# A change to a kernel

A Trainium2 kernel in Tile. Each change is traced through the code before it is run; then its result is given, and at the end why.

## The inputs

From the reference program:

~~~python
D_MODEL = 2048
BATCH = 1
SEQ = 512
DEPTH = 1
DEC_BATCH = 8
DEC_SEQ = 1
PAST_LEN = 4096
PAGE_SIZE = 128
MIX_WIDTH = D_MODEL
DN_WIDTH = MIX_WIDTH // 2
DN_HEADS = 8
DN_HEAD_DIM = DN_WIDTH // DN_HEADS
CONV_W = 4
CHUNK = 64
POOL_WIDTH = MIX_WIDTH - DN_WIDTH
POOL_WINDOWS = (2, 4, 8, 16)
N_POOL_GROUPS = len(POOL_WINDOWS)
POOL_GROUP = POOL_WIDTH // N_POOL_GROUPS
POOL_BUF = max(POOL_WINDOWS) - 1
D_FF = -(-8 * D_MODEL // (3 * 256)) * 256
IN_COLS = 4 * DN_WIDTH + 2 * DN_HEADS + POOL_WIDTH
EPS = 1e-6
kernel_name = "hymba_gdn_pool_decoder_step"
_drawn_inputs = setup_inputs
def setup_inputs(seed: int = 0) -> dict:
    key = jax.random.key(seed)
    ks = jax.random.split(key, 20)
    f32 = jnp.float32
    def nrm(k, shape, scale):
        return jax.random.normal(k, shape, f32) * scale
    x_prompt = nrm(ks[0], (BATCH, SEQ, D_MODEL), 1.0)
    x_sample = nrm(ks[1], (DEC_BATCH, DEC_SEQ, D_MODEL), 1.0)
    state_delta = nrm(ks[2], (DEPTH, DEC_BATCH, DN_HEADS, DN_HEAD_DIM, DN_HEAD_DIM), DN_HEAD_DIM ** -0.5)
    state_conv = nrm(ks[3], (DEPTH, DEC_BATCH, CONV_W - 1, 3 * DN_WIDTH), 1.0)
    state_pool = nrm(ks[4], (DEPTH, DEC_BATCH, POOL_BUF, POOL_WIDTH), 1.0)
    norm_mix = 1.0 + nrm(ks[5], (DEPTH, D_MODEL), 0.02)
    w_in = nrm(ks[6], (DEPTH, D_MODEL, IN_COLS), D_MODEL ** -0.5)
    conv_w = nrm(ks[7], (DEPTH, CONV_W, 3 * DN_WIDTH), CONV_W ** -0.5)
    a_log = jnp.log(jax.random.uniform(ks[8], (DEPTH, DN_HEADS), f32, 1.0, 16.0))
    dt = jnp.exp(jax.random.uniform(ks[9], (DEPTH, DN_HEADS), f32, math.log(1e-3), math.log(1e-1)))
    dt_bias = dt + jnp.log(-jnp.expm1(-dt))
    dn_norm = 1.0 + nrm(ks[10], (DEPTH, DN_HEAD_DIM), 0.02)
    w_pool = nrm(ks[11], (DEPTH, N_POOL_GROUPS, POOL_GROUP, POOL_GROUP), POOL_GROUP ** -0.5)
    pool_scale = 1.0 + nrm(ks[12], (DEPTH, POOL_WIDTH), 0.1)
    w_out = nrm(ks[13], (DEPTH, MIX_WIDTH, D_MODEL), (2 * DEPTH * MIX_WIDTH) ** -0.5)
    norm_ffn = 1.0 + nrm(ks[14], (DEPTH, D_MODEL), 0.02)
    w_gate_up = nrm(ks[15], (DEPTH, D_MODEL, 2 * D_FF), D_MODEL ** -0.5)
    w_down = nrm(ks[16], (DEPTH, D_FF, D_MODEL), (2 * DEPTH * D_FF) ** -0.5)
    norm_final = 1.0 + nrm(ks[17], (D_MODEL,), 0.02)
    return {"x_prompt": x_prompt, "x_sample": x_sample,
            "state_delta": state_delta, "state_conv": state_conv, "state_pool": state_pool,
            "norm_mix": norm_mix, "w_in": w_in, "conv_w": conv_w, "a_log": a_log,
            "dt_bias": dt_bias, "dn_norm": dn_norm, "w_pool": w_pool, "pool_scale": pool_scale,
            "w_out": w_out, "norm_ffn": norm_ffn, "w_gate_up": w_gate_up, "w_down": w_down,
            "norm_final": norm_final}
def setup_inputs(seed=0):
    import zlib
    import numpy as np
    out = dict(_drawn_inputs(seed))
    spreads = {}
    factors = {'dn_norm': 8.0, 'norm_ffn': 5.457, 'norm_final': 2.816}
    for name, (base, spread) in spreads.items():
        noise = np.random.default_rng([zlib.crc32(name.encode()), seed]).standard_normal(out[name].shape)
        drawn = base * np.exp(spread * noise) if base else spread * noise
        out[name] = __import__('jax').numpy.asarray(drawn.astype(out[name].dtype))
    for name, factor in factors.items():
        out[name] = (out[name] * factor).astype(out[name].dtype)
    return out
~~~

## The kernel

This version passes the check below. Parts that the changes do not touch are left out, as marked.

~~~python
from contextlib import ExitStack
import concourse.bass as bass
import concourse.tile as tile
from concourse import mybir
from concourse._compat import with_exitstack
from concourse.masks import make_identity
F32 = mybir.dt.float32
F32R = mybir.dt.float32r
I32 = mybir.dt.int32
AF = mybir.ActivationFunctionType
ALU = mybir.AluOpType
AX = mybir.AxisListType
PSUM = bass.MemoryType.PSUM
DRAM = bass.MemoryType.DRAM
P = 128
D = 2048
KT = D // P
NB = 8
SEQ = 512
NTOK = NB + SEQ
H = 8
# ... lines 22 to 26 left out
CHUNKS = ((0, 264), (264, 520))
HALF = NTOK // 2
FP = FT // 2
SIZES = (7, 7, 8)
HG = 8
BUFS = {
# ... lines 33 to 35 left out
SKEW = 3
AHEAD = 2000
class Weave:
    def __init__(self):
        self.tracks, self.wait, self.now = ([], []), [0, 0], 0
    def add(self, task, track=0, delay=0):
        self.tracks[track].append((task, self.now + delay))
    def step(self):
        self.now += 1
        for i, tasks in enumerate(self.tracks):
            self.wait[i] -= 1
            while tasks and self.wait[i] <= 0 and self.now >= tasks[0][1]:
                n = next(tasks[0][0], None)
                if n is None:
                    tasks.pop(0)
                else:
                    self.wait[i] = n
# ... lines 53 to 56 left out
def decoder_kernel(ctx, tc, x_prompt, x_sample, state_delta, state_conv, state_pool, norm_mix, w_in,
# ... lines 58 to 61 left out
    te, act, dve, pool, sp = nc.tensor, nc.scalar, nc.vector, nc.gpsimd, nc.sync
    const = ctx.enter_context(tc.tile_pool(name="const", bufs=1))
    dram = ctx.enter_context(tc.tile_pool(name="dram", bufs=1, space=DRAM))
    ps_mm = ctx.enter_context(tc.tile_pool(name="ps_mm", bufs=3, space=PSUM))
    ps_dn = ctx.enter_context(tc.tile_pool(name="ps_dn", bufs=5, space=PSUM))
    wpl = ctx.enter_context(tc.tile_pool(name="wpl", bufs=3))
    xs_ = ExitStack()
    xpl = xs_.enter_context(tc.tile_pool(name="xpl", bufs=1))
    mpl = ctx.enter_context(tc.tile_pool(name="mpl", bufs=1, side="right"))
    c1s = ExitStack()
    c1 = c1s.enter_context(tc.tile_pool(name="c1", bufs=1, side="right"))
    def pst():
        return ps_dn.tile([P, 512], F32, tag="dn", name="dn")
    ident = const.tile([P, P], F32, name="ident")
# ... lines 76 to 101 left out
    xh = xpl.tile([P, KT, NTOK], F32R, name="xh")
    xl = xpl.tile([P, KT, NTOK], F32R, name="xl")
    mixa = mpl.tile([P, 8, NTOK], F32, name="mixa")
    mixb = mpl.tile([P, 8, NTOK], F32, name="mixb")
    mix = [mixa[:, k, :] for k in range(8)] + [mixb[:, k, :] for k in range(8)]
    xhk = [xh[:, k, :] for k in range(KT)]
    xlk = [xl[:, k, :] for k in range(KT)]
    xs_d = dram.tile([KT, P, NTOK], F32, name="xs_d")
    h_d = dram.tile([KT, P, NTOK], F32, name="h_d")
    a_d = dram.tile([FP, P, 8, HALF], F32, name="a_d")
    weave = Weave()
    def granule(view, k0, n, mcols, parts=None):
        raw = wpl.tile([P, HG * P], F32, tag="raw", name="raw")
        hi = wpl.tile([P, HG * P], F32R, tag="hi", name="hi")
        lo = wpl.tile([P, HG * P], F32R, tag="lo", name="lo")
        f = n * mcols
        def load():
            sp.dma_start(raw[:, :f].rearrange("p (k c) -> p k c", k=n), view[:, k0:k0 + n, :])
        def cut(eng):
            if eng is act:
                act.copy(hi[:, :f], raw[:, :f])
            else:
                dve.tensor_tensor(lo[:, :f], raw[:, :f], hi[:, :f].bitcast(F32), op=ALU.subtract)
        if parts is None:
            with tc.high_priority(offset=AHEAD):
                load()
                cut(act)
                cut(dve)
        else:
            parts.append((load, cut))
        return (hi[:, :f].rearrange("p (k c) -> p k c", k=n),
                lo[:, :f].rearrange("p (k c) -> p k c", k=n))
    def weights(view, K, parts=None):
        ng = -(-K // HG)
        sizes = [K // ng + (1 if i < K % ng else 0) for i in range(ng)]
        out = []
        k0 = 0
        for n in sizes:
            hi, lo = granule(view, k0, n, P, parts)
            for j in range(n):
                out.append((hi[:, j, :], lo[:, j, :]))
            k0 += n
        return out
    def accumulators():
        return [ps_mm.tile([P, c1 - c0], F32, tag="mm", name="mm") for c0, c1 in CHUNKS]
    def step(acc, w, hi, lo, ci, k):
        c0, c1 = CHUNKS[ci]
        wh, wl = w[k]
# ... lines 150 to 165 stand in the diff
                step(acc, w, hi, lo, 1, i - skew)
                if i < K + skew - 1:
                    weave.step()
        finish(1)
        weave.step()
    def split(hi, lo, src):
        act.copy(hi, src)
        dve.tensor_tensor(lo, src, hi.bitcast(F32), op=ALU.subtract)
    def part(hk, half, k0=0, k1=8):
        return (mixa, mixb)[hk][:, k0:k1, HALF * half:HALF * half + HALF]
    def subtract(dst, a, b, eng=dve):
        n = dst.shape[1]
        for r in (slice(0, n // 2), slice(n // 2, n)):
            eng.tensor_tensor(dst[:, r, :], a[:, r, :], b[:, r, :], op=ALU.subtract)
    def mixed(k0, k1):
        b11, t1, b21, b22 = (part(hk, half, k0, k1) for hk in range(2) for half in range(2))
        subtract(b22, b22, t1)
        subtract(b21, b21, b22)
        subtract(t1, b22, b11, pool)
    def pow_mhalf(out, src):
        n = src.shape[0]
        pool.tensor_tensor(out, src, mhalf[:n, :src.shape[1]], op=ALU.pow)
# ... lines 188 to 194 left out
    def win_view(c0):
        return w_in[0].rearrange("(k p) c -> p k c", p=P)[:, :, c0:c0 + P]
    prm = const.tile([P, 160], F32, name="prm")
    wba_raw = c1.tile([P, KT, 16], F32, name="wba_raw")
    wba = c1.tile([P, KT, 32], F32R, name="wba")
    adt = c1.tile([P, 2 * H], F32, name="adt")
    def cw(i, t):
        return prm[:, i * 24 + t:i * 24 + t + 1]
    def nmix(k):
        return prm[:, 96 + k:97 + k]
    def nffn(k):
        return prm[:, 112 + k:113 + k]
    def nfin(k):
        return prm[:, 128 + k:129 + k]
# ... lines 209 to 214 stand in the diff
        ss0 = ph0.tile([P, 10], F32, name="ss0", bufs=1)
        rs0 = ph0.tile([P, 8], F32, name="rs0", bufs=1)
        rb = ph0.tile([P, NTOK], F32, name="rb", bufs=1)
        sel = ph0.tile([P, NB], F32, name="sel", bufs=1)
        xts = [ph0.tile([P, D if ti else P], F32, name=f"xt{ti}", bufs=1) for ti in range(5)]
        def span(ti):
# ... lines 221 to 227 stand in the diff
                dve.scalar_tensor_tensor(sq, src, 1.0, src, op0=ALU.mult, op1=ALU.mult, accum_out=out)
        def roots(ti, parts=1):
            s, r = ss0[:, 2 * ti:2 * ti + 1], rs0[:, ti:ti + 1]
            if parts == 2:
                dve.tensor_tensor(s, s, ss0[:, 2 * ti + 1:2 * ti + 2], op=ALU.add)
            dve.tensor_scalar(s, s, 1.0 / D, EPS, op0=ALU.mult, op1=ALU.add)
            pow_mhalf(r, s)
        def spread(ti):
            dg = ph0.tile([P, P], F32, name="dg")
            dve.tensor_scalar(dg, ident, rs0[:, ti:ti + 1], None, op0=ALU.mult)
# ... lines 238 to 284 stand in the diff
        sp.dma_start(adt[:, 0:H], a_log[0:1, :].broadcast_to([P, H]))
        sp.dma_start(adt[:, H:2 * H], dt_bias[0:1, :].broadcast_to([P, H]))
        pool.affine_select(out=sel, in_=ones[:, 0:NB], compare_op=ALU.is_ge, fill=0.0, base=0,
# ... lines 288 to 435 stand in the diff
    HB = H * NB
    u_d = dram.tile([HB, P], F32, name="u_d")
    kns = const.tile([P, H, NB], F32, name="kns")
    sgb = const.tile([P, 2, H, NB], F32, name="sgb")
    with ExitStack() as p1:
        p1.enter_context(tc.manual_schedule(engines={mybir.EngineType.PE}))
# ... lines 442 to 448 stand in the diff
            def take(n):
                for x in tiles:
                    if x[1] + n <= x[0].shape[1]:
                        x[1] += n
                        return x[0][:, x[1] - n:x[1]]
                raise ValueError(n)
            return take
        gcs = gt.tile([P, NCH, H], F32, name="gcs")
        negc = gt.tile([P, NCH, H], F32, name="negc")
        edec = gt.tile([P, NCH, H], F32, name="edec")
        egl = gt.tile([P, NCH, H], F32, name="egl")
        btok = gt.tile([P, 5, H], F32, name="btok")
        gcr_d = dram.tile([H, SEQ], F32, name="gcr_d")
        def gates():
            take = scratch("aq", "g3")
            bas = d1tile("s0", [32, NTOK], "bas")
            for c0, c1 in CHUNKS:
                pa = pst()[:32, :c1 - c0]
                for k in range(KT):
                    te.matmul(pa, wba[:, k, :], xh[:, k, c0:c1], start=(k == 0), stop=False)
                    te.matmul(pa, wba[:, k, :], xl[:, k, c0:c1], start=False, stop=(k == KT - 1))
                    if k % 4 == 3:
                        yield 1
                dve.tensor_copy(bas[:, c0:c1], pa)
            yield 2
            pt = pst()
            for c in range(NCH):
                te.transpose(pt[:, 32 * c:32 * c + 32], bas[:, NB + P * c:NB + P * (c + 1)], ident[:32, :32])
            pt2 = pst()
            te.transpose(pt2[:NB, 0:32], bas[:, 0:NB], ident[:32, :32])
            bt2 = take(160).rearrange("p (c j) -> p c j", c=5)
            dve.memset(bt2[:, 4, :], 0.0)
            dve.tensor_copy(bt2[:, 0:4, :], pt[:, 0:128].rearrange("p (c j) -> p c j", c=4))
# ... lines 482 to 484 left out
            al, db = adt[:, 0:H], adt[:, H:2 * H]
            eb = take(5 * H).rearrange("p (c h) -> p c h", c=5)
# ... lines 487 to 490 left out
            ax = take(5 * H).rearrange("p (c h) -> p c h", c=5)
# ... lines 492 to 511 left out
            dve.scalar_tensor_tensor(gtok, ax, -1.0, al.rearrange("p (o h) -> p o h", o=1).broadcast_to([P, 5, H]),
# ... lines 513 to 526 left out
            for c in range(NCH):
                te.matmul(pr[:H, P * c:P * (c + 1)], gtok[:, c, :], triu, start=True, stop=True)
            gr = d1tile("vs", [H, SEQ], "gr")
            dve.tensor_copy(gr, pr[:H, :])
            sp.dma_start(gcr_d, gr)
            es = take(2 * H)[:NB].rearrange("p (a h) -> p a h", a=2)
            act.activation(es[:, 0, :], gtok[:NB, 4, :], AF.Exp)
            dve.tensor_copy(es[:, 1, :], btok[:NB, 4, :])
            ds_ = take(2 * H * NB)[:NB].rearrange("p (a b) -> p a b", b=NB)
            dve.tensor_tensor(ds_, es.rearrange("p a (h o) -> p (a h) o", o=1).broadcast_to([NB, 2 * H, NB]),
                              ident[:NB, :NB].rearrange("p (o b) -> p o b", o=1).broadcast_to([NB, 2 * H, NB]),
                              op=ALU.mult)
            yield 4
            pe_ = pst()
            te.matmul(pe_[:, 0:128], ones[:NB, :], ds_.rearrange("p a b -> p (a b)"), start=True, stop=True)
# ... lines 542 to 548 stand in the diff
        kqs = gt.tile([P, H, NB, 2], F32, name="kqs")
        vsm = gt.tile([P, H, NB], F32, name="vsm")
        rcnt = gt.tile([P, 4, 16], F32, name="rcnt")
        def load_rows(rows, tags):
            out = []
            r0 = 0
            for tag in tags:
                n = min(rows.shape[0] - r0, SEQ)
                if n < P:
                    nt = d1tile(tag, [P, P], "nt")
                    sp.dma_start(nt[:n, :], rows[r0:r0 + n, :])
                    out.append((r0, [nt[:n, :]]))
                else:
                    n = n // P * P
                    nt = d1tile(tag, [P, NCH, P], "nt")
                    sp.dma_start(nt[:, :n // P, :], rows[r0:r0 + n, :].rearrange("(j p) c -> p j c", p=P))
# ... lines 565 to 567 left out
        def turned(dst, pieces):
            for r0, tiles in pieces:
                pt = pst()
                n = 0
                for t in tiles:
                    m = t.shape[0]
                    te.transpose(pt[:, n:n + m], t, ident[:m, :m])
                    n += m
                dve.tensor_copy(dst[:, r0:r0 + n], pt[:, :n])
                yield 1
        def states():
# ... lines 579 to 585 left out
            for i in range(3):
                wv = prm[:, i * 24:(i + 1) * 24].rearrange("p (t o) -> p t o", o=1).broadcast_to([P, 24, NB])
# ... lines 588 to 608 left out
                dve.tensor_scalar(rcnt[:, gi, :], itf, float(2 << gi), None, op0=ALU.mult)
            sp.dma_start(nc_sample[0, :, 0:2, :], state_conv[0, :, 1:3, :])
            sp.dma_start(np_sample[0, :, 0:14, :], state_pool[0, :, 1:15, :])
        utfs = []
        for i in range(2):
            ut = gt.tile([P, 2, NCH, P], F32, name=f"utf{i}")
            pool.memset(ut, 0.0)
            utfs.append(ut)
        sck = gt.tile([P, H, 3, NCH], F32, name="sck")
        nd_d = dram.tile([H, 4, NCH, 32, 32], F32, name="nd_d")
        ud_d = dram.tile([H, 4, 2, NCH, 32, 32], F32, name="ud_d")
        def v3(a):
            return a.rearrange("p (c j) -> p c j", c=NCH)
        def bc3(a):
# ... lines 623 to 643 stand in the diff
                dve.scalar_tensor_tensor(y, ext[:, i:i + SEQ], cw(i, t), y, op0=ALU.mult, op1=ALU.add)
            act.activation(out, y, AF.Silu)
            pool.tensor_copy(ccp[:, :, t], ext[:, SEQ:SEQ + 3])
        def decay(h):
            gcb = d1tile("g3", [P, SEQ], "gcb")
            sp.dma_start(gcb, gcr_d[h:h + 1, :].broadcast_to([P, SEQ]))
            dm = d1tile("g3", [P, SEQ], "dm")
            for c in range(NCH):
                dve.scalar_tensor_tensor(dm[:, ck(c)], gcb[:, ck(c)], gcs[:, c, h:h + 1], mneg,
                                         op0=ALU.subtract, op1=ALU.min)
            act.activation(dm, dm, AF.Exp)
            return gcb, dm
        def squares(src, ss):
            junk = d1tile("junk", [P, P], "junk")
            for c in range(NCH):
                act.activation(junk, src[:, ck(c)], AF.Square, accum_out=ss[:, c:c + 1])
        def keys(h):
            kT, nn = mixb[:, h % 4, 0:SEQ], mixb[:, 4 + h % 4, 0:SEQ]
            kd = kds[h] = d1tile("kd", [P, SEQ], "kd")
# ... lines 663 to 667 left out
            for c in range(NCH):
                te.transpose(ktp[:, ck(c)], kT[:, ck(c)], ident)
# ... lines 670 to 807 left out
        def sample_norms():
# ... lines 809 to 817 left out
            kk, qq = kqs[:, :, :, 0], kqs[:, :, :, 1]
            sq = take(192).rearrange("p (a h b) -> p a h b", a=3, h=H)
# ... lines 820 to 877 left out
        def conv_out():
            for half in range(2):
                pt = pst()
# ... lines 881 to 887 left out
            pt = pst()
# ... lines 889 to 892 left out
        def z_tile(h):
            w = weights(win_view(3072 + h * P), KT)
            def evict(ci, c0, c1, acc):
                act.activation(mix[h][:, c0:c1], acc, AF.Silu)
            product(w, xhk, xlk, evict)
        wpv = w_pool[0].rearrange("g (k p) c -> p g k c", p=P)
        def pool_tile(t, operands):
# ... lines 900 to 904 left out
            def evict(ci, c0, c1, acc):
                if ci == 0:
                    act.copy(pe0[:, 15:15 + 256], acc[:, NB:264])
                    act.copy(pcs[:, :, t], acc[:, 0:NB])
                else:
                    act.copy(pe0[:, 15 + 256:15 + 512], acc)
# ... lines 911 to 914 left out
            while d < win:
                lo = 15 - (win - 2 * d)
# ... lines 917 to 922 left out
            dve.scalar_tensor_tensor(pw[:, NB:NTOK], cur[:, 15:527], 1.0 / win, pe0[:, 15:527],
                                     op0=ALU.mult, op1=ALU.subtract)
            dve.tensor_tensor(pw[:, 0:NB], spv[:, :, t], pcs[:, :, t], op=ALU.add)
            dve.scalar_tensor_tensor(pw[:, 0:NB], pw[:, 0:NB], 1.0 / win, pcs[:, :, t],
                                     op0=ALU.mult, op1=ALU.subtract)
            hi, lo = operands(t)
            split(hi, lo, pw)
        def pool_mix(gi, dh, dl):
            hi, lo = granule(wpv[:, gi], 0, 2, 256)
            yield 1
            for mo in range(2):
                w = [(hi[:, k, mo * P:(mo + 1) * P], lo[:, k, mo * P:(mo + 1) * P]) for k in range(2)]
                m = 8 + 2 * gi + mo
                for ci, (c0, c1) in enumerate(CHUNKS):
                    acc = {ci: pst()[:, :c1 - c0]}
                    for k in range(2):
                        step(acc, w, dh, dl, ci, k)
                    with tc.high_priority(offset=AHEAD):
                        act.activation(mix[m][:, c0:c1], acc[ci], AF.Copy, scale=pscale(m - 8))
                    yield 1
        def pool_out():
            pt = pst()
            te.transpose(pt[:64, 0:P], pcs.rearrange("p b t -> p (b t)"), ident)
            st = d1tile("st", [P, P], "st")
            dve.tensor_copy(st[:64, :], pt[:64, 0:P])
# ... lines 948 to 950 left out
            pt = pst()
            te.transpose(pt[:120, 0:P], pcp.rearrange("p j t -> p (j t)"), ident)
            st = d1tile("st", [P, P], "st")
            dve.tensor_copy(st[:120, :], pt[:120, 0:P])
            sp.dma_start(np_prompt[0, 0].rearrange("j (t p) -> (j t) p", p=P), st[:120, :])
        def qv_tiles(h):
            utf = utfs[h % 2].rearrange("p a c j -> p (a c) j")
            for q in range(4):
                r = slice(32 * q, 32 * q + 32)
                sp.dma_start(utf[r, :, r], ud_d[h, q].rearrange("a c s j -> s (a c) j"))
            qT = d1tile("s0", [P, SEQ], "qT")
            qkv_tile(0, h, qT)
            vT = d1tile("s2", [P, SEQ], "vT")
            qkv_tile(2, h, vT)
            weave.add(delta(h, qT, vT), 0, 1)
        kds = {}
# ... lines 967 to 973 stand in the diff
                weave.add(keys(h), 1, 16)
            weave.add(eliminate(b), 1)
            for h in range(4 * b, 4 * b + 4):
                z_tile(h)
            for h in range(4 * b, 4 * b + 4):
                qv_tiles(h)
        weave.add(conv_out())
        weave.add(sample_norms())
        for h in range(H):
            weave.add(sample_product(h))
        weave.add(sample_out())
        splits = {}
        def operands(t):
            gi = t // 2
            if gi not in splits:
                tags = ("ext", "ext") if gi == 3 else (("aq", "vs"), ("qts", "xt_"))[gi % 2]
# ... lines 990 to 999 left out
        subtract(part(0, 1), part(0, 1), part(0, 0))
        for k in order[:14]:
            split(xhk[k], xlk[k], mix[k])
        w = weights(w_out[0].rearrange("(k p) c -> p k c", p=P)[:, :, 8 * P:9 * P], KT)
        acc_out = [ps_mm.tile([P, HALF], F32, tag="mm", name="mm") for _ in range(3)]
        def step_out(i, half):
            k = order[i]
            (wh, wl), c = w[k], slice(HALF * half, HALF * half + HALF)
            acc = acc_out[2 if half else k // 8]
            start, stop = i == 0 or not half and i == 8, i == KT - 1 or not half and i == 7
            te.matmul(acc, wh, xhk[k][:, c], start=start, stop=False)
            te.matmul(acc, wh, xlk[k][:, c], start=False, stop=False)
            te.matmul(acc, wl, xhk[k][:, c], start=False, stop=stop)
        for i in range(KT + SKEW):
            if i == 14:
                weave.finish(1)
                for k in order[14:]:
                    split(xhk[k], xlk[k], mix[k])
            if i < KT:
                step_out(i, 0)
            if i >= SKEW:
                step_out(i - SKEW, 1)
# ... lines 1022 to 1027 stand in the diff
        return stack, stack.enter_context(tc.tile_pool(name=name, bufs=bufs, side=side, reuse_waits="tile"))
    f12s, f12 = stacked("f12", side="right")
    def form_tiles(pool_, name):
        return tuple(pool_.tile([P, 8, HALF], F32R, name=name + x) for x in "hl")
    b11, b21 = form_tiles(f12, "b11"), form_tiles(f12, "b21")
    p2as, p2a = stacked("p2a", side="right")
    sqa = p2a.tile([P, NTOK], F32, name="sqa")
    rb2 = p2a.tile([P, NTOK], F32, name="rb2")
    sc0s, sc0 = stacked("sc0", side="right")
    t4s, t4p = stacked("t4p", side="right")
    p2s, p2 = stacked("p2", side="right")
    cm = p2.tile([P, 3, HALF], F32, name="cmo")
    wov = w_out[0].rearrange("(k p) c -> p k c", p=P)
    forms = {"B11": (xh[:, 0:8, 0:HALF], xl[:, 0:8, 0:HALF]), "B21": (xh[:, 8:16, 0:HALF], xl[:, 8:16, 0:HALF]),
             "B22": (xh[:, 8:16, HALF:], xl[:, 8:16, HALF:]), "T1": (xh[:, 0:8, HALF:], xl[:, 0:8, HALF:]),
# ... lines 1043 to 1048 left out
    fb = mixb.rearrange("p k c -> p (k c)")
    quarters = mixa[:, 0:4, :].rearrange("p k c -> p (k c)").rearrange("p (q c) -> p q c", q=8)
    rows = [mix[m] for m in (4, 5, 10, 11, 12, 13, 14, 15)]
    def load_raw(src, t=None):
        if t is None:
            t = wpl.tile([P, HG * P], F32, tag="raw", name="raw")
        t = t[:, :src.shape[1] * P]
        sp.dma_start(t.rearrange("p (k c) -> p k c", c=P), src)
        return t
    def cut_raw(raw, pool_=wpl):
        n = raw.shape[1]
        hi = pool_.tile([P, HG * P], F32R, tag="hi", name="hi")[:, :n]
        lo = pool_.tile([P, HG * P], F32R, tag="lo", name="lo")[:, :n]
        act.copy(hi, raw)
        dve.tensor_tensor(lo, raw, hi.bitcast(F32), op=ALU.subtract)
        return [x.rearrange("p (k c) -> p k c", c=P) for x in (hi, lo)]
    def passes(acc, w, form, start=True, stop=True, ks=None):
        (wh, wl), (xf, xg) = w, forms[form]
        for k in ks or range(wh.shape[1]):
            te.matmul(acc, wh[:, k, :], xf[:, k, :], start=start and k == 0, stop=False)
            te.matmul(acc, wh[:, k, :], xg[:, k, :], start=False, stop=False)
            te.matmul(acc, wl[:, k, :], xf[:, k, :], start=False, stop=stop and k == wh.shape[1] - 1)
    class Pair:
        def __init__(self, view, out):
            self.view, self.out, self.raw, self.w, self.bank, self.between = view, out, {}, {}, {}, {}
        def load(self, name, t=None):
            self.raw[name] = load_raw(self.view(int(name[1]) - 1, int(name[2]) - 1), t)
        def cut(self, name, pool_=wpl):
# ... lines 1077 to 1193 left out
    def roots(half):
        pn = pst()
        for j, t0 in enumerate((0, P, HALF - P)):
            te.matmul(pn[:, 2 * j:2 * j + 2], sqa[:, HALF * half + t0:HALF * half + t0 + P], ones[:, 0:2],
                      start=True, stop=True)
        sv = p2a.tile([P, 3], F32, tag="sv", name="sv")
        rv = p2a.tile([P, 3], F32, tag="rv", name="rv")
        dve.tensor_scalar(sv, pn[:, 0:6].rearrange("p (j o) -> p j o", o=2)[:, :, 0], 1.0 / D, EPS,
                          op0=ALU.mult, op1=ALU.add)
        pow_mhalf(rv, sv)
        return rv
# ... lines 1205 to 1209 left out
    def spread(half, dg):
        pb = pst()[:, :HALF]
        te.matmul(pb, ones, dg, start=True, stop=True)
        act.copy(rb2[:, HALF * half:HALF * half + HALF], pb)
# ... lines 1214 to 1217 left out
    def normed(hk, half, k0, k1, eng=dve):
        x, rb = part(hk, half, k0, k1), rb2[:, HALF * half:HALF * half + HALF]
        eng.tensor_tensor(x, x, rb.rearrange("p (o c) -> p o c", o=1).broadcast_to([P, k1 - k0, HALF]), op=ALU.mult)
    def mix_t1(k0, k1, eng=dve):
        x = part(0, 0, k0, k1)
        eng.tensor_tensor(x, part(0, 1, k0, k1), x, op=ALU.subtract)
    def cut_form(name, src, k0=0, k1=8):
        hi, lo = forms[name]
# ... lines 1226 to 1239 left out
    def squares_out(now=False):
        while ready and (now or ready[0][1] + 1 < clock[0]):
            m, _ = ready.pop(0)
            sq = p2.tile([P, NTOK], F32, tag="sq", name="sq")
# ... lines 1244 to 1261 left out
    for k0 in (0, 6):
# ... lines 1263 to 1281 left out
    for half, c in enumerate(halves):
# ... lines 1283 to 1324 left out
        dve.tensor_tensor(x, x, acc, op=ALU.add)
    def finish(i, half, acc):
        c = slice(HALF * half, HALF * half + HALF)
        add_to(i, half, acc)
        sq = p2.tile([P, NTOK], F32, tag="sq", name="sq")[:, c]
# ... lines 1330 to 1332 left out
    for half in range(2):
# ... lines 1334 to 1420 left out
    def second(step):
        if step == 0:
            gu[2].load("A22")
            cut_form("T4", part(1, 0))
            gu[2].load("A21", fb[:, 0:1024])
        elif step == 1:
            gu[2].load("A12")
        elif step == 2:
            gu[2].cut("A11")
            gu[2].add("S3")
        elif step == 3:
            gu[2].cut("A22")
        else:
            gu[2].cut("S3")
            gu[2].add("S2")
# ... lines 1436 to 1439 left out
    def fetch(name, part_):
        n = SIZES[part_]
        staged[name] = []
        for r in range(0, n, 2):
            k = min(2, n - r)
            if part_ == 0:
                st = rows[len(spare) % len(rows)]
                spare.append(name)
            else:
                st = stage[-1][1].tile([P, NTOK], F32, tag="st", name="st", bufs=7)
            st = st.rearrange("p (k c) -> p k c", k=2)[:, 0:k, :]
            fp = sum(SIZES[:part_]) + r
            pool.dma_start(st, a_d[fp:fp + k, :, QUARTER.index(name), :].rearrange("k p c -> p k c"))
            staged[name].append((r, st))
    def fill(name, part_):
        if name not in staged:
            fetch(name, part_)
        hi, lo = forms[name]
# ... lines 1458 to 1462 left out
    def squares(now=False):
        if ready and (now or ready[0][3] < clock[0]):
            m, c0, c1, _ = ready.pop(0)
            x = mix[m][:, c0:c1]
            first = m == 2 * ORDER[0]
            sq = sq2 if first else wdp.tile([P, NTOK], F32, tag="sq", name="sq")
# ... lines 1469 to 1472 left out
    def add_up(eng=pool):
        while adding:
            sq, total = adding.pop(0)
            eng.tensor_tensor(total, total, sq, op=ALU.add)
    def down_pair(part_, mp):
        q0, q1 = sum(SIZES[:part_]), sum(SIZES[:part_ + 1])
        def out(i, half, a, b):
            m, c0 = 2 * mp + i, HALF * half
# ... lines 1481 to 1489 left out
    ORDER = (3, 2, 5, 6, 7, 4, 0, 1)
# ... lines 1491 to 1495 left out
    def turn(events, p, r21, part_=0):
        for x in events:
            if x[0] == "+":
                p.load(x[1:], r21 if x == "+A21" else None)
            elif x[0] in "A-":
                p.cut(x.strip("-"))
            elif x[0] == "S":
                p.add(x)
            elif x[0] == "<":
                fetch(x[1:], part_)
            else:
                fill(x, part_)
# ... lines 1508 to 1519 left out
    def cross(part_, last, done=None, then=None):
# ... lines 1521 to 1547 left out
    def tokens(t, r, kgs=range(4)):
# ... lines 1549 to 1551 left out
        for kg in kgs:
            pt = pst()[:NT]
# ... lines 1554 to 1629 left out
    for i, (shape, dtype) in enumerate(_OUTS):
# ... lines 1631 to 1636 left out
~~~

## The check

Each version is built for the chip and then run in the instruction-level simulator with its race detector on. The run must end, and the outputs must be finite and agree with the reference within bounds. A version can fail by a data race, a semaphore race, a deadlock, NaN or inf, wrong values, a read of memory that it has not written, or a refusal by the build. The simulator fills memory that was never written with NaN and refuses most reads of bytes that still belong to an earlier tile. Tile gives a tile its slot at its first write; tiles of one tag take their slots in the order in which the code first writes them, while other ready work may be reordered; a deadlock over slots is found when the kernel is built.

## Change 1, to the kernel above

~~~diff
--- before.py
+++ after.py
@@ -150,16 +150,15 @@
         te.matmul(acc[ci], wh, hi[k][:, c0:c1], start=(k == 0), stop=False)
         te.matmul(acc[ci], wh, lo[k][:, c0:c1], start=False, stop=False)
         te.matmul(acc[ci], wl, hi[k][:, c0:c1], start=False, stop=(k == len(w) - 1))
-    def product(w, hi, lo, evict, acc=None, done=0, skew=SKEW):
+    def product(w, hi, lo, evict, skew=SKEW):
         K = len(w)
-        acc = acc or accumulators()
+        acc = accumulators()
         def finish(ci):
             with tc.high_priority(offset=AHEAD):
                 evict(ci, *CHUNKS[ci], acc[ci])
         for i in range(K + skew):
             if i < K:
-                if i >= done:
-                    step(acc, w, hi, lo, 0, i)
+                step(acc, w, hi, lo, 0, i)
                 if i == K - 1:
                     finish(0)
             if i >= skew:
@@ -209,6 +208,19 @@
     def pscale(k):
         return prm[:, 144 + k:145 + k]
     dnw = prm[:, 152:153]
+    pres = ExitStack()
+    pre = pres.enter_context(tc.tile_pool(name="pre", bufs=1))
+    ccs = pre.tile([P, NB, 24], F32, name="ccs")
+    def columns():
+        ext = pre.tile([P, 3 + SEQ], F32, tag="ext", name="ext", bufs=2)
+        pool.memset(ext[:, 0:3], 0.0)
+        return ext
+    def to_columns(ext, t, ci, acc):
+        if ci == 0:
+            act.copy(ext[:, 3:3 + 256], acc[:, NB:264])
+            act.copy(ccs[:, :, t], acc[:, 0:NB])
+        else:
+            act.copy(ext[:, 3 + 256:3 + 512], acc)
     with tc.tile_pool(name="ph0", bufs=2) as ph0, tc.high_priority(offset=10 * AHEAD), tc.manual_schedule():
         pr1 = ph0.tile([P, P], F32, name="pr1", bufs=1)
         pr2 = ph0.tile([32, P], F32, name="pr2", bufs=1)
@@ -221,7 +233,7 @@
             return slice(NB + P * (ti - 1), NB + P * ti) if ti else slice(0, NB)
         def square_sums(ti, eng, cols=slice(0, D), j=0):
             src, out = xts[ti][:, cols], ss0[:, 2 * ti + j:2 * ti + j + 1]
-            sq = ph0.tile([P, D], mybir.dt.bfloat16, name=f"sq{j}", bufs=1)[:, :src.shape[1]]
+            sq = ph0.tile([P, D // 2 if j else D], mybir.dt.bfloat16, name=f"sq{j}", bufs=1)[:, :src.shape[1]]
             if eng is act:
                 act.activation(sq, src, AF.Square, accum_out=out)
             else:
@@ -238,47 +250,57 @@
             pb = pst()
             te.matmul(pb[:, :P], ones, dg, start=True, stop=True)
             return pb
-        def rows(ti, pb):
+        def on_all(ti, pb):
             dve.tensor_copy(rb[:, span(ti)], pb[:, :P])
         class Block:
-            def __init__(self, ti, kg):
-                self.ti, self.kg = ti, kg
-                self.half = (mixa, mixb)[kg // 2]
-                self.raw = self.half[:, 4 * (kg % 2):4 * (kg % 2) + 4, span(ti)]
-                self.hi = xh[:, 4 * kg:4 * kg + 4, span(ti)]
-                self.lo = xl[:, 4 * kg:4 * kg + 4, span(ti)]
+            def __init__(self, ci, j):
+                self.ci, self.k = ci, 2 * j
+                self.cols = slice(NB + 256 * ci, NB + 256 * ci + 256)
+                self.raw = (mixa, mixb)[j // 4][:, self.k % 8:self.k % 8 + 2, self.cols]
+                self.hi = xh[:, self.k:self.k + 2, self.cols]
+                self.lo = xl[:, self.k:self.k + 2, self.cols]
             def turn(self):
                 self.pt = pt = pst()
-                for kk in range(4):
-                    k = 4 * self.kg + kk
-                    te.transpose(pt[:, kk * P:(kk + 1) * P], xts[self.ti][:, k * P:(k + 1) * P], ident)
+                for kk in range(2):
+                    for t in range(2):
+                        c = 256 * kk + P * t
+                        te.transpose(pt[:, c:c + P], xts[1 + 2 * self.ci + t][:, (self.k + kk) * P:(self.k + kk + 1) * P],
+                                     ident)
             def fetch(self):
-                act.copy(self.raw, self.pt.rearrange("p (k c) -> p k c", k=4))
-            def norm(self):
-                self.xm = ph0.tile([P, 4, P], F32, name="xm", bufs=4)
-                for kk in range(4):
-                    dve.scalar_tensor_tensor(self.xm[:, kk, :], self.raw[:, kk, :], nmix(4 * self.kg + kk),
-                                             rb[:, span(self.ti)], op0=ALU.mult, op1=ALU.mult)
+                act.copy(self.raw, self.pt.rearrange("p (k c) -> p k c", k=2))
+            def norm(self, n=None):
+                if not n:
+                    self.xm = ph0.tile([P, 2, 256], F32, name="xm", bufs=4)
+                c = slice(0, 256) if n is None else slice(P * n, P * n + P)
+                r = slice(self.cols.start + c.start, self.cols.start + c.stop)
+                for kk in range(2):
+                    dve.scalar_tensor_tensor(self.xm[:, kk, c], self.pt[:, 256 * kk + c.start:256 * kk + c.stop],
+                                             nmix(self.k + kk), rb[:, r], op0=ALU.mult, op1=ALU.mult)
             def high(self):
                 act.copy(self.hi, self.xm)
-            def low(self, eng):
-                eng.tensor_tensor(self.lo, self.xm, self.hi.bitcast(F32), op=ALU.subtract)
+            def low(self):
+                dve.tensor_tensor(self.lo, self.xm, self.hi.bitcast(F32), op=ALU.subtract)
         def load_x(ti):
             sp.dma_start(xts[ti], x_prompt[0][P * (ti - 1):P * ti, :])
+        parts = []
+        w_first = weights(win_view(1024), KT, parts)
+        w_second = weights(win_view(1024 + P), KT // 2, parts)
+        raw3 = wpl.tile([P, HG * P], F32, tag="raw", name="raw")
+        hi3, lo3 = (ph0.tile([P, HG * P], F32R, name=f"{x}3", bufs=1) for x in ("hi", "lo"))
+        w_second += [tuple(x[:, k * P:(k + 1) * P] for x in (hi3, lo3)) for k in range(HG)]
         load_x(1)
         sp.dma_start(pr1[96:112, :], norm_mix[0].rearrange("(t p) -> t p", p=P))
         sp.dma_start(pr1[112:128, :], norm_ffn[0].rearrange("(t p) -> t p", p=P))
         sp.dma_start(pr1[0:96, :], conv_w[0].rearrange("i (t p) -> (i t) p", p=P))
+        sp.dma_start(xts[0], x_sample.rearrange("b s (k p) -> (b s k) p", p=P))
         load_x(2)
-        sp.dma_start(xts[0], x_sample.rearrange("b s (k p) -> (b s k) p", p=P))
+        parts[0][0]()
         load_x(3)
+        parts[1][0]()
         load_x(4)
+        parts[2][0]()
         sp.dma_start(wba_raw, w_in[0].rearrange("(k p) c -> p k c", p=P)[:, :, 4096:4112])
-        parts = []
-        w_first = weights(win_view(1024), KT, parts)
-        w_second = weights(win_view(1024 + P), KT, parts)
-        for load, cut in parts[:3]:
-            load()
+        sp.dma_start(raw3.rearrange("p (k c) -> p k c", k=HG), win_view(1024 + P)[:, HG:2 * HG, :])
         sp.dma_start(pr2[0:16, :], norm_final.rearrange("(t p) -> t p", p=P))
         sp.dma_start(pr2[16:24, :], pool_scale[0].rearrange("(t p) -> t p", p=P))
         sp.dma_start(pr2[24:25, :], dn_norm[0:1, :])
@@ -288,148 +310,124 @@
                            pattern=[[-KT, NB]], channel_multiplier=1)
         pool.affine_select(out=sel, in_=sel, compare_op=ALU.is_ge, fill=0.0, base=KT - 1,
                            pattern=[[KT, NB]], channel_multiplier=-1)
+        acc_first, acc_second = accumulators(), [None, None]
+        ext_first, ext_second = columns(), columns()
+        B = [Block(ci, j) for ci in range(2) for j in range(8)]
+        half = slice(0, D // 2), slice(D // 2, D)
+        def first(ci, j):
+            for k in (2 * j, 2 * j + 1):
+                step(acc_first, w_first, xhk, xlk, ci, k)
+        def second(ci, j):
+            if acc_second[ci] is None:
+                acc_second[ci] = ps_mm.tile([P, CHUNKS[ci][1] - CHUNKS[ci][0]], F32, tag="mm", name="mm")
+            for k in (2 * j, 2 * j + 1):
+                step(acc_second, w_second, xhk, xlk, ci, k)
+        def spill(kg):
+            m, r = (mixa, mixb)[kg // 2], slice(4 * (kg % 2), 4 * (kg % 2) + 4)
+            pool.dma_start(xs_d[4 * kg:4 * kg + 4].rearrange("k p c -> p k c"), m[:, r, :])
+        square_sums(1, act, half[0], 0)
+        square_sums(1, dve, half[1], 1)
         ptp = pst()
         te.transpose(ptp[:, 0:128], pr1, ident)
+        pt0 = pst()
+        te.transpose(pt0[:, 0:P], xts[0], ident)
+        roots(1, 2)
+        square_sums(0, act, slice(0, P))
         dve.tensor_copy(prm[:, 0:128], ptp[:, 0:128])
-        acc_first, acc_second = accumulators(), accumulators()
-        B = [Block(ti, kg) for ti in (1, 2) for kg in range(4)]
-        B += [Block(ti, kg) for ti, kg in ((3, 0), (3, 1), (4, 0), (4, 1), (3, 2), (4, 2), (3, 3), (4, 3))]
-        def first(ci, k0, k1):
-            for k in range(k0, k1):
-                step(acc_first, w_first, xhk, xlk, ci, k)
-        def second(ci, k0, k1):
-            for k in range(k0, k1):
-                step(acc_second, w_second, xhk, xlk, ci, k)
-        def spill(kg):
-            half, r = (mixa, mixb)[kg // 2], slice(4 * (kg % 2), 4 * (kg % 2) + 4)
-            sp.dma_start(xs_d[4 * kg:4 * kg + 4].rearrange("k p c -> p k c"), half[:, r, :])
-        square_sums(1, act, slice(0, D // 2), 0)
-        square_sums(1, dve, slice(D // 2, D), 1)
-        B[0].turn()
-        B[1].turn()
-        B[0].fetch()
-        roots(1, 2)
-        B[1].fetch()
-        square_sums(0, act, slice(0, P))
-        square_sums(2, act)
-        B[2].turn()
-        pb = spread(1)
-        rows(1, pb)
-        B[3].turn()
-        B[2].fetch()
         sb = ph0.tile([P, P], F32, name="sb", bufs=1)
         dve.tensor_scalar(sb, ones, ss0[:, 0:1], None, op0=ALU.mult)
-        B[0].norm()
-        roots(2)
         pb = pst()
         te.matmul(pb[:, :NB], sb, sel, start=True, stop=True)
+        for h in range(2):
+            act.copy((mixa, mixb)[h][:, :, 0:NB],
+                     pt0[:, 0:P].rearrange("p (b k) -> p k b", k=KT)[:, 8 * h:8 * h + 8, :])
         dve.tensor_scalar(rb[:, 0:NB], pb[:, :NB], 1.0 / D, EPS, op0=ALU.mult, op1=ALU.add)
         pow_mhalf(rb[:, 0:NB], rb[:, 0:NB])
-        B[3].fetch()
-        pt0 = pst()
-        te.transpose(pt0[:, 0:P], xts[0], ident)
-        B[4].turn()
-        B[1].norm()
+        pb1 = spread(1)
+        square_sums(2, act, half[0], 0)
+        square_sums(2, dve, half[1], 1)
+        roots(2, 2)
+        on_all(1, pb1)
+        for i in range(3):
+            B[i].turn()
+        parts[0][1](act)
+        B[0].norm(0)
+        B[0].fetch()
+        pb2 = spread(2)
+        B[1].norm(0)
+        on_all(2, pb2)
+        B[0].norm(1)
         B[0].high()
-        for half in range(2):
-            act.copy((mixa, mixb)[half][:, :, 0:NB],
-                     pt0[:, 0:P].rearrange("p (b k) -> p k b", k=KT)[:, 8 * half:8 * half + 8, :])
-        B[5].turn()
-        pb = spread(2)
-        B[4].fetch()
-        B[2].norm()
-        B[1].high()
-        B[0].low(pool)
-        B[5].fetch()
-        B[6].turn()
-        B[3].norm()
-        B[1].low(pool)
-        B[2].high()
-        rows(2, pb)
-        B[6].fetch()
-        B[7].turn()
-        B[3].high()
-        B[7].fetch()
-        B[4].norm()
-        B[3].low(pool)
-        B[2].low(dve)
-        square_sums(3, act)
-        B[5].norm()
-        parts[0][1](act)
-        B[4].high()
-        B[4].low(pool)
-        B[5].high()
-        for i in range(8, 12):
-            B[i].turn()
+        parts[0][1](dve)
+        B[1].fetch()
         xms = ph0.tile([P, KT, NB], F32, name="xms", bufs=1)
-        for half in range(2):
-            r = slice(8 * half, 8 * half + 8)
-            dve.tensor_tensor(xms[:, r, :], (mixa, mixb)[half][:, :, 0:NB],
-                              prm[:, 96 + 8 * half:104 + 8 * half].rearrange("p (k o) -> p k o", o=1)
+        for h in range(2):
+            r = slice(8 * h, 8 * h + 8)
+            dve.tensor_tensor(xms[:, r, :], (mixa, mixb)[h][:, :, 0:NB],
+                              prm[:, 96 + 8 * h:104 + 8 * h].rearrange("p (k o) -> p k o", o=1)
                               .broadcast_to([P, 8, NB]), op=ALU.mult)
         dve.tensor_tensor(xms, xms, rb[:, 0:NB].rearrange("p (o b) -> p o b", o=1).broadcast_to([P, KT, NB]),
                           op=ALU.mult)
-        B[6].norm()
-        roots(3)
         act.copy(xh[:, :, 0:NB], xms)
-        parts[0][1](dve)
-        B[6].high()
-        B[5].low(pool)
+        B[0].low()
+        B[1].norm(1)
         dve.tensor_tensor(xl[:, :, 0:NB], xms, xh[:, :, 0:NB].bitcast(F32), op=ALU.subtract)
-        pb3 = spread(3)
-        B[7].norm()
-        parts[1][1](act)
-        B[7].high()
-        B[6].low(pool)
-        parts[1][1](dve)
-        B[7].low(dve)
-        rows(3, pb3)
-        B[8].fetch()
-        B[9].fetch()
-        square_sums(4, act)
-        B[10].fetch()
-        first(0, 0, 4)
-        B[8].norm()
-        B[8].high()
-        B[9].norm()
-        roots(4)
-        B[12].turn()
-        first(0, 4, 8)
-        parts[2][1](act)
-        B[11].fetch()
-        B[9].high()
-        pb4 = spread(4)
-        B[13].turn()
-        B[8].low(pool)
-        parts[2][1](dve)
-        rows(4, pb4)
-        B[9].low(pool)
-        first(0, 8, 12)
-        B[12].fetch()
-        B[13].fetch()
-        first(0, 12, 16)
-        for i in range(10, 19):
+        pbs = {}
+        for i in range(17):
+            if i + 2 < 16:
+                B[i + 2].fetch()
+            if i + 1 < 16:
+                B[i + 1].high()
+            if i == 1:
+                parts[1][1](act)
+            if i == 2:
+                square_sums(3, act)
+            if i == 3:
+                parts[2][1](act)
+            if i == 4:
+                square_sums(4, act)
+            if i == 6:
+                act.copy(hi3, raw3)
+            if i + 2 < 16:
+                B[i + 2].norm()
+            if i + 1 < 16:
+                B[i + 1].low()
+            if i == 1:
+                parts[1][1](dve)
+            if i == 3:
+                roots(3)
+                parts[2][1](dve)
+            if i == 4:
+                pbs[3] = spread(3)
+            if i == 5:
+                roots(4)
+                on_all(3, pbs[3])
+            if i == 6:
+                pbs[4] = spread(4)
+                dve.tensor_tensor(lo3, raw3, hi3.bitcast(F32), op=ALU.subtract)
+                on_all(4, pbs[4])
+            ci, j = divmod(i, 8)
             if i < 16:
-                B[i].norm()
-            if i + 4 < 16:
-                B[i + 4].turn()
-                B[i + 4].fetch()
+                first(ci, j)
+            if i + 3 < 16:
+                B[i + 3].turn()
+            if i == 7:
+                to_columns(ext_first, H, 0, acc_first[0])
+            if i in (9, 11, 13, 15):
+                spill((i - 9) // 2)
+            if 4 <= i < 12:
+                second(0, i - 4)
             if i == 11:
-                second(0, 0, 4)
-            if i == 13:
-                second(0, 4, 8)
-            if 11 <= i < 17:
-                B[i - 1].high()
-            if 12 <= i < 18:
-                B[i - 2].low((dve, pool, pool)[i % 3])
-            if i in (14, 16, 17, 18):
-                first(1, 4 * (i - 15) if i > 14 else 0, 4 * (i - 14) if i > 14 else 4)
+                to_columns(ext_second, H + 1, 0, acc_second[0])
+            if i == 15:
+                to_columns(ext_first, H, 1, acc_first[1])
+            if 11 <= i < 16:
+                second(1, i - 11)
+            if i == 16:
+                for j in range(5, 8):
+                    second(1, j)
         split(wba[:, :, 0:16], wba[:, :, 16:32], wba_raw)
-        for kg in (2, 3, 0, 1):
-            spill(kg)
-        parts[3][0]()
-        parts[3][1](act)
-        parts[3][1](dve)
+        to_columns(ext_second, H + 1, 1, acc_second[1])
         ptq = pst()
         te.transpose(ptq[:, 0:25], pr2[:25, :], ident[:25, :25])
         dve.tensor_copy(prm[:, 128:153], ptq[:, 0:25])
@@ -442,7 +440,7 @@
         gt = p1.enter_context(tc.tile_pool(name="gt", bufs=1))
         d1 = p1.enter_context(tc.tile_pool(name="d1", bufs=1))
         def d1tile(tag, shape, name, dtype=F32):
-            return d1.tile(shape, dtype, tag=tag, name=name, bufs=BUFS[tag])
+            return (pre if tag == "ext" else d1).tile(shape, dtype, tag=tag, name=name, bufs=BUFS[tag])
         def scratch(*tags):
             width = {"nb": 1024, "u": 1024}
             tiles = [[d1tile(t, [P, width.get(t, SEQ)], "sc_" + t), 0] for t in tags]
@@ -542,7 +540,6 @@
             dve.tensor_copy(sgb.rearrange("p a h b -> p (a h b)"), pe_[:, 0:128])
         scv = gt.tile([P, 24, NB], F32, name="scv")
         spv = gt.tile([P, NB, 8], F32, name="spv")
-        ccs = gt.tile([P, NB, 24], F32, name="ccs")
         ccp = gt.tile([P, 3, 24], F32, name="ccp")
         pcs = gt.tile([P, NB, 8], F32, name="pcs")
         pcp = gt.tile([P, POOLBUF, 8], F32, name="pcp")
@@ -623,21 +620,12 @@
             return a.rearrange("p (c o) -> p c o", o=1).broadcast_to([P, NCH, P])
         def ck(c):
             return slice(P * c, P * (c + 1))
-        def qkv_tile(sec, h, out, w=None, acc=None, done=0):
+        def qkv_tile(sec, h, out, ext=None):
             t = sec * 8 + h
-            ext = d1tile("ext", [P, 3 + SEQ], "ext")
-            pool.memset(ext[:, 0:3], 0.0)
-            def evict(ci, c0, c1, acc):
-                if ci == 0:
-                    act.copy(ext[:, 3:3 + 256], acc[:, NB:264])
-                    act.copy(ccs[:, :, t], acc[:, 0:NB])
-                else:
-                    act.copy(ext[:, 3 + 256:3 + 512], acc)
-            if done < KT:
-                product(w or weights(win_view(sec * 1024 + h * P), KT), xhk, xlk, evict, acc, done)
-            else:
-                for ci, (c0, c1) in enumerate(CHUNKS):
-                    evict(ci, c0, c1, acc[ci])
+            if ext is None:
+                ext = columns()
+                product(weights(win_view(sec * 1024 + h * P), KT), xhk, xlk,
+                        lambda ci, c0, c1, acc: to_columns(ext, t, ci, acc))
             y = d1tile("y", [P, SEQ], "y")
             dve.tensor_scalar(y, ext[:, 0:SEQ], cw(0, t), None, op0=ALU.mult)
             for i in range(1, 4):
@@ -967,7 +955,7 @@
         for b in range(2):
             for h in range(4 * b, 4 * b + 4):
                 qkv_tile(1, h, mixb[:, h % 4, 0:SEQ],
-                         *{0: (w_first, acc_first, KT), 1: (w_second, acc_second, 8)}.get(h, ()))
+                         {0: ext_first, 1: ext_second}.get(h))
                 if h == 0:
                     weave.add(states())
                     weave.add(gates(), 1)
@@ -1022,6 +1010,7 @@
             weave.step()
         mixed(2, 8)
         mixed(0, 2)
+    pres.close()
     c1s.close()
     def stacked(name, bufs=1, side="left"):
         stack = ExitStack()
~~~

### Trace

1. The hunks, in order.
   - `product` loses `acc` and `done`, and always calls `accumulators()`.
   - A left-side pool `pre` opens, holding `ccs` [P,8,24] and tag `ext` with bufs=2. New helpers are `columns` and `to_columns`.
   - `sq1` shrinks to D//2 columns.
   - `rows` becomes `on_all`. `Block` becomes two k-tiles by 256 columns, and `norm` reads PSUM `self.pt` and `rb`. `raw3` (wpl tag raw), `hi3` and `lo3` (ph0) are added, and the loads are reordered.
   - Most of the ph0 schedule becomes a loop `for i in range(17)`. Accumulators use ps_mm tag `mm` and turns use ps_dn tag `dn`. Spills move to the gpsimd queue.
   - `d1tile` routes `ext` to `pre`, `ccs` leaves `gt`, `qkv_tile` takes `ext`, its callers pass `ext_first` and `ext_second`, and `pres.close()` is added.

2. `product` with `done` gone: do any callers still pass it? The printed callers `z_tile` and `qkv_tile` pass four arguments. With h=0 or 1, `qkv_tile` skips `product` altogether. Some callers are in left-out lines.

3. ps_mm has three slots. First writes run `acc_first[0]` at i=0, `acc_second[0]` at i=4 (`second(0, 0)`), `acc_first[1]` at i=8 and `acc_second[1]` at i=11. Does the fourth find a slot? `to_columns(ext_first, H, 0, acc_first[0])` at i=7 holds the last reads of `acc_first[0]`, and it is issued on ACT before anything that needs the fourth tile. No cycle arises there.
   - `second(1, ...)` covers j = 0..4 for i = 11..15 and j = 5..7 at i=16, so all eight.
   - `first(1, j)` runs for i = 8..15, also all eight.
   - `second(0, ...)` covers j = 0..7 for i = 4..11, and its eviction at i=11 follows `second(0, 7)`.

4. ps_dn has five slots. The PE order is ptp, pt0, pb, pb1, B0, B1, B2, pb2, then B3 at i=0. B0 needs only the fifth slot. B1 needs ptp back, whose reader `dve.tensor_copy(prm[:, 0:128], ...)` comes early. B2 needs pt0 (the ACT sample copies) and pb2 needs pb (the DVE `rb[:, 0:NB]` read), and both precede. In the loop B[i+3] is turned while B[i+2] has already been fetched and normed, so few tiles are live, with pbs[3] and pbs[4] adding one each. The order closes this.

5. wpl tag `raw` has three slots and four tiles: parts 0, 1, 2 and `raw3`. The `raw3` load sits on sync after `wba_raw` and waits for `parts[0][1](dve)`. That cut needs the parts[0] load and ACT's copy, both issued earlier. Only pr2 and adt queue behind it, and the cut reads neither. The tags `hi` and `lo` get three tiles each, since `hi3` and `lo3` live in ph0. The `raw3` readers at i=6 are `act.copy(hi3, raw3)` and then `lo3`. The k=8 weights are first used by `second(0, 4)` at i=8, after them.

6. Operands of the new `norm`: DVE reads `self.pt` in PSUM and `rb` in SBUF, so there is one PSUM tensor input, with `nmix` as a pointer scalar. VectorE may take at most one tensor input from PSUM, so this is legal. The gpsimd spill reads SBUF and writes DRAM, also legal. Shapes agree at [P,256] everywhere.

7. Who writes `rb` before `norm` reads it? `rb` is `ph0.tile([P, NTOK], ..., bufs=1)`. The printed lines write it in two places: `rb[:, 0:NB]`, and `on_all(ti, pb)` into `rb[:, span(ti)]`. Spans: ti=1 is 8:136, ti=2 is 136:264, ti=3 is 264:392, ti=4 is 392:520.
   - Before the loop: `B[0].norm(0)` and `B[1].norm(0)` read 8:136 after `on_all(1, pb1)`. `B[0].norm(1)` reads 136:264 after `on_all(2, pb2)`, and `B[1].norm(1)` comes later still.
   - i=0: `B[2].norm()` reads 8:264, all written.
   - i=5: `B[7].norm()` reads 8:264, also written. After it, `on_all(3, pbs[3])` writes 264:392.

8. i=6: `B[i + 2].norm()` is B[8]. `B = [Block(ci, j) for ci in range(2) for j in range(8)]` makes index 8 Block(1, 0), with `self.cols = slice(264, 520)`. With n=None, c is 0:256 and r is 264:520. The instruction therefore reads `rb[:, 264:520]`. Columns 392:520 come only from `on_all(4, pbs[4])`, which stands lower in the same trip, under `if i == 6:` after `pbs[4] = spread(4)`. Could the scheduler put that write first? The block is under `tc.manual_schedule()`, and dependencies follow program order in any case: the later write is a write-after-read against this read. Both are on DVE, `norm` ahead of `on_all`. No memset of `rb` is printed, and the diff and the listing together show this region whole.

9. Does anything else fill those columns? The tile has one slot, and its only earlier writes cover 0:8, 8:136, 136:264 and 264:392. The read of 128 columns per partition, in both kk passes, finds bytes the kernel never wrote. They would carry NaN into `xm`, then `xh[:, 0:2, 392:520]`, and on to the products.

10. B[9] at i=7 reads after `on_all(4)`, so only B[8] is hit. `roots(4)` at i=5 does precede `spread(4)`; the fault is only in where `on_all(4)` sits relative to B[8].

11. Remaining places. `spill(kg)` runs at i = 9, 11, 13, 15 for kg = 0..3 and needs blocks up to 9, 11, 13, 15. `B[i + 2].fetch()` has issued them by i = 7, 9, 11, 13. Pool `pre` opens above `xpl` and closes after p1 and before the xpl stack, so the left-side nesting holds. `ext` gets bufs=2 in `columns`; `BUFS["ext"]` is in left-out lines.
    - Space: `hi3` and `lo3` add 8 KiB, `sq1` gives back 2 KiB, `xm` stays at 2 KiB per slot, and `pre` adds about 5 KiB in this phase. The total cannot be formed from the printed lines.

12. Weighing: the slot orders in steps 3 to 5 close. Step 8 is certain on every schedule, because program order itself puts the reader before the only writer. The forecast is that the run stops at B[8]'s norm on a read of never-written `rb` columns 392:520. If that read is let through, it would surface as NaN.

Verdict before the run: it reads memory that it has not written, or goes out of bounds (chance of passing: 4 in 100).

### Result

The version read memory that it had not written, or went out of bounds.

~~~text
RuntimeError: Attempt to read data for sbuf tensor rb_134 (id: 29) accessed memory that's partially uninitialized
~~~

## Trying a fix

Step 8 found this fault: the tile `rb_134` in the message is `rb`, and its partially uninitialized read fits B[8]'s norm before `on_all(4, pbs[4])`. The repair must put `spread(4)` and that write ahead of the norm in trip 6; `roots(4)` already precedes both.

~~~diff
--- before.py
+++ after.py
@@ -389,4 +389,6 @@
             if i == 6:
                 act.copy(hi3, raw3)
+                pbs[4] = spread(4)
+                on_all(4, pbs[4])
             if i + 2 < 16:
                 B[i + 2].norm()
@@ -404,7 +406,5 @@
                 on_all(3, pbs[3])
             if i == 6:
-                pbs[4] = spread(4)
                 dve.tensor_tensor(lo3, raw3, hi3.bitcast(F32), op=ALU.subtract)
-                on_all(4, pbs[4])
             ci, j = divmod(i, 8)
             if i < 16:
~~~

All of `rb[:, 264:520]` is then written before B[8] reads it. The new risk is a wait cycle: DVE now waits for the spread matmul before B[7]'s low. TensorE reaches that matmul with only earlier blocks' lows, and its order is unchanged; the five `dn` slots are taken in the same order. No tile is added. What remains is a second fault that the stopped run hid, perhaps in left-out lines. Chance of passing: 87 in 100.

The patched version passed the check.

The run confirms that writing all of `rb` before B[8]'s norm cures the fault and that the new DVE wait closes no cycle; no chip ran it. One word of the forecast is too strong: "only earlier blocks' lows" leaves out the `dg` scaling and the weight cuts, also issued earlier. Given up is the work that stood on VectorE between `spread(4)` and the read of its result, the `lo3` subtraction; trip 5, after `roots(4)`, looks like another place.

## Why change 1 failed

The rule that decides the case is that every byte a VectorE instruction reads needs a writer ahead of it in program order; it comes from the stated check.

Before the change, `rows(4, pb4)` stood ahead of the loop that norms B[10], the first block of token tile 4, and a block covered one token tile.

A chip would be harmed too (not run): the code puts the read before its only producer, so `xm`, and from it `xh` and `xl`, would be scaled by whatever SBUF held.

The trace in hindsight. The forecast was right, and the patched version's pass agrees with it. Step 8 decided it, with the spans of step 7 and the count of step 9.

Three side remarks are false, and none bears on the cause. Step 2's "With h=0 or 1, `qkv_tile` skips `product` altogether" holds only for the calls with section 1, which are given `ext_first` or `ext_second`; `qkv_tile(0, h, qT)` and `qkv_tile(2, h, vT)` still call `product` for those heads. Step 5's "Only pr2 and adt queue behind it" omits later sync-queue transfers, such as the `granule` loads and `sp.dma_start(gcr_d, gr)`. Step 6's "Shapes agree at [P,256] everywhere" fails for `norm(0)` and `norm(1)`, which handle 128 columns.

Steps 2 and 11 left callers, `BUFS["ext"]` and the space total open. Both versions were built and reached the simulator, so space and slot deadlock are settled for them, and the patched version's full run settles the callers.

To carry over. When a software-pipelined loop is regrouped so that one block spans two token tiles, list for the first block of each half every column it reads, and check that the producers of both tiles stand earlier in program order, down to the order inside one trip.
